# A change to a kernel

A Trainium2 kernel in Tile. Each change is traced through the code before it is run; then its result is given, and at the end why.

## The reference

~~~python
import jax, jax.numpy as jnp
from jax import lax
import numpy as np
D_MODEL = 2048
BATCH = 1
SEQ = 256
DEPTH = 1
DEC_BATCH = 8
DEC_SEQ = 4
PAST_LEN = 2048
PAGE_SIZE = 128
D_MIX = D_MODEL
D_CONV = D_MIX // 2
N_CONV_HEADS = 4
D_POOL = D_MIX - D_CONV
N_POOL_GROUPS = 4
POOL_GROUP_W = D_POOL // N_POOL_GROUPS
POOL_WINDOWS = (2, 4, 8, 16)
POOL_MAX = 16
CONV_W = 31
D_FF = 4 * D_MODEL
D_IN = 2 * D_CONV + D_POOL
EPS = 1e-6
kernel_name = "hymba_style_conformer_conv_multiscale_pool_decoder_step"
def rmsnorm(x, g):
    xf = x.astype(jnp.float32)
    y = xf * lax.rsqrt(jnp.mean(xf * xf, axis=-1, keepdims=True) + EPS)
    return (y * g.astype(jnp.float32)).astype(x.dtype)
def layernorm(x, g, b):
    xf = x.astype(jnp.float32)
    mu = jnp.mean(xf, axis=-1, keepdims=True)
    var = jnp.mean(jnp.square(xf - mu), axis=-1, keepdims=True)
    y = (xf - mu) * lax.rsqrt(var + EPS)
    return (y * g.astype(jnp.float32) + b.astype(jnp.float32)).astype(x.dtype)
def depthwise_causal_conv(u_ext, w, b):
    c = u_ext.shape[-1]
    y = lax.conv_general_dilated(
        u_ext, w[:, None, :].astype(u_ext.dtype), window_strides=(1,), padding="VALID",
        dimension_numbers=("NWC", "WIO", "NWC"), feature_group_count=c)
    return y + b
def multiscale_pool(z_ext, pos0):
    bsz, L, _ = z_ext.shape
    H = POOL_MAX - 1
    T = L - H
    zf = z_ext.astype(jnp.float32).reshape(bsz, L, N_POOL_GROUPS, POOL_GROUP_W)
    cs = jnp.concatenate([jnp.zeros_like(zf[:, :1]), jnp.cumsum(zf, axis=1)], axis=1)
    win = jnp.array(POOL_WINDOWS, dtype=jnp.int32)
    hi = H + 1 + jnp.arange(T, dtype=jnp.int32)
    lo = hi[:, None] - win[None, :]
    g_idx = jnp.arange(N_POOL_GROUPS)[None, :]
    s = cs[:, hi] - cs[:, lo, g_idx]
    pos = pos0 + jnp.arange(T, dtype=jnp.int32)
    cnt = jnp.minimum(win[None, :], pos[:, None] + 1).astype(jnp.float32)
    d = s / cnt[None, :, :, None] - zf[:, H:]
    return d.astype(z_ext.dtype)
def trunk_layer(x, hist_conv, hist_pool, pos0, norm1_g, w_in, b_in, conv_w, conv_b,
                ln_g, ln_b, pool_w, pool_scale, w_out, norm2_g, w_ff1, w_ff2):
    bsz, T, _ = x.shape
    h = rmsnorm(x, norm1_g)
    proj = jnp.einsum("btd,de->bte", h, w_in) + b_in
    a, gate, z = proj[..., :D_CONV], proj[..., D_CONV:2 * D_CONV], proj[..., 2 * D_CONV:]
    u = a * jax.nn.sigmoid(gate)
    u_ext = jnp.concatenate([hist_conv.astype(u.dtype), u], axis=1)
    c = jax.nn.silu(layernorm(depthwise_causal_conv(u_ext, conv_w, conv_b), ln_g, ln_b))
    z_ext = jnp.concatenate([hist_pool.astype(z.dtype), z], axis=1)
    d = multiscale_pool(z_ext, pos0)
    p = jnp.einsum("btgc,gce->btge", d, pool_w).reshape(bsz, T, D_POOL) * pool_scale
    mix = jnp.concatenate([c, p], axis=-1)
    x = x + jnp.einsum("btm,md->btd", mix, w_out)
    h2 = rmsnorm(x, norm2_g)
    f = jnp.square(jax.nn.relu(jnp.einsum("btd,df->btf", h2, w_ff1)))
    x = x + jnp.einsum("btf,fd->btd", f, w_ff2)
    return x, u_ext[:, -(CONV_W - 1):], z_ext[:, -(POOL_MAX - 1):]
def setup_inputs(seed: int = 0) -> dict:
    key = jax.random.key(seed)
    ks = jax.random.split(key, 20)
    n = jax.random.normal
    f32 = jnp.float32
    return {
        "x_prompt": n(ks[0], (BATCH, SEQ, D_MODEL), f32),
        "x_sample": n(ks[1], (DEC_BATCH, DEC_SEQ, D_MODEL), f32),
        "state_conv": 0.5 * n(ks[2], (DEPTH, DEC_BATCH, CONV_W - 1, D_CONV), f32),
        "state_pool": n(ks[3], (DEPTH, DEC_BATCH, POOL_MAX - 1, D_POOL), f32),
        "norm1_g": 1.0 + 0.02 * n(ks[4], (DEPTH, D_MODEL), f32),
        "w_in": n(ks[5], (DEPTH, D_MODEL, D_IN), f32) * D_MODEL ** -0.5,
        "b_in": 0.02 * n(ks[6], (DEPTH, D_IN), f32),
        "conv_w": n(ks[7], (DEPTH, CONV_W, D_CONV), f32) * CONV_W ** -0.5,
        "conv_b": 0.02 * n(ks[8], (DEPTH, D_CONV), f32),
        "ln_g": 1.0 + 0.02 * n(ks[9], (DEPTH, D_CONV), f32),
        "ln_b": 0.02 * n(ks[10], (DEPTH, D_CONV), f32),
        "pool_w": n(ks[11], (DEPTH, N_POOL_GROUPS, POOL_GROUP_W, POOL_GROUP_W), f32) * POOL_GROUP_W ** -0.5,
        "pool_scale": 1.0 + 0.1 * n(ks[12], (DEPTH, D_POOL), f32),
        "w_out": n(ks[13], (DEPTH, D_MIX, D_MODEL), f32) * D_MIX ** -0.5,
        "norm2_g": 1.0 + 0.02 * n(ks[14], (DEPTH, D_MODEL), f32),
        "w_ff1": n(ks[15], (DEPTH, D_MODEL, D_FF), f32) * D_MODEL ** -0.5,
        "w_ff2": n(ks[16], (DEPTH, D_FF, D_MODEL), f32) * D_FF ** -0.5,
        "norm_f": 1.0 + 0.02 * n(ks[17], (D_MODEL,), f32),
    }
def reference(x_prompt, x_sample, state_conv, state_pool, norm1_g, w_in, b_in, conv_w, conv_b,
              ln_g, ln_b, pool_w, pool_scale, w_out, norm2_g, w_ff1, w_ff2, norm_f):
    xp, xs = x_prompt, x_sample
    conv_p, pool_p, conv_s, pool_s = [], [], [], []
    zc = jnp.zeros((BATCH, CONV_W - 1, D_CONV), x_prompt.dtype)
    zp = jnp.zeros((BATCH, POOL_MAX - 1, D_POOL), x_prompt.dtype)
    for l in range(DEPTH):
        params = (norm1_g[l], w_in[l], b_in[l], conv_w[l], conv_b[l], ln_g[l], ln_b[l],
                  pool_w[l], pool_scale[l], w_out[l], norm2_g[l], w_ff1[l], w_ff2[l])
        xp, cp, pp = trunk_layer(xp, zc, zp, 0, *params)
        xs, cs_, ps_ = trunk_layer(xs, state_conv[l], state_pool[l], PAST_LEN, *params)
        conv_p.append(cp); pool_p.append(pp); conv_s.append(cs_); pool_s.append(ps_)
    y_prompt = rmsnorm(xp, norm_f)
    y_sample = rmsnorm(xs, norm_f)
    new_conv_prompt = jnp.stack(conv_p, axis=0)
    new_pool_prompt = jnp.stack(pool_p, axis=0)
    new_conv_sample = jnp.stack(conv_s, axis=0)
    new_pool_sample = jnp.stack(pool_s, axis=0)
    return (y_prompt, y_sample, new_conv_prompt, new_pool_prompt, new_conv_sample, new_pool_sample)
_drawn_inputs = setup_inputs
def setup_inputs(seed=0):
    import zlib
    import numpy as np
    out = dict(_drawn_inputs(seed))
    spreads = {}
    factors = {'conv_b': 3.792, 'ln_g': 6.448, 'ln_b': 7.948, 'norm2_g': 3.435, 'norm_f': 2.812}
    for name, (base, spread) in spreads.items():
        noise = np.random.default_rng([zlib.crc32(name.encode()), seed]).standard_normal(out[name].shape)
        drawn = base * np.exp(spread * noise) if base else spread * noise
        out[name] = __import__('jax').numpy.asarray(drawn.astype(out[name].dtype))
    for name, factor in factors.items():
        out[name] = (out[name] * factor).astype(out[name].dtype)
    return out
~~~

## The kernel

This version passes the check below.

~~~python
import itertools
from contextlib import ExitStack, contextmanager
import concourse.bass as bass
import concourse.tile as tile
from concourse import mybir
from concourse._compat import with_exitstack
from concourse.masks import make_identity
F32 = mybir.dt.float32
F32R = mybir.dt.float32r
AF = mybir.ActivationFunctionType
ALU = mybir.AluOpType
AX = mybir.AxisListType
PSUM = bass.MemoryType.PSUM
P = 128
D = 2048
SEQ = 256
NB, NS = 8, 4
T = SEQ + NB * NS
TB = T // 3
DC = DP = 1024
DFF = 8192
CW = 31
CH = CW - 1
PH = 15
EPS = 1e-6
KT = D // P
N8 = DC // P
WINDOWS = (2, 4, 8, 16)
FCH = 2048
US = CH + NS
UO = CH + SEQ
UL = UO + NB * US
ZS = PH + NS
ZO = PH + SEQ
ZL = ZO + NB * ZS
LATER = 1000000
SEQUENCE = [("conv", 0), ("conv", 1), ("conv", 2), ("conv", 3)]
for _g in range(4):
    SEQUENCE += [("pool", 3 - _g), ("conv", 4 + _g)]
GROUPS = (3, 2, 1, 0)
def weight_blocks():
    for kind, i in SEQUENCE:
        cols = (i * P, DC + i * P) if kind == "conv" else (2 * DC + 2 * i * P, 2 * DC + (2 * i + 1) * P)
        for r in range(0, D, 1024):
            yield "w_in", r, cols
    yield "pool_w", 0, (0, P)
    for r in (DC, 0):
        for c in range(0, D, 256):
            yield "w_out", r, (c, c + P)
    for ch in range(0, DFF, FCH):
        for c in range(ch, ch + FCH, 256):
            for r in range(0, D, 1024):
                yield "w_ff1", r, (c, c + P)
        for c in range(0, D, 256):
            for r in range(ch, ch + FCH, 1024):
                yield "w_ff2", r, (c, c + P)
SHARE = {"first": 2, "second": 4, "conv": 7, "pool": 5, "pool_w": 3, "w_out": 6}
VEC = (("norm1_g", 16), ("b_in", 24), ("conv_b", 8), ("ln_g", 8), ("ln_b", 8), ("pool_scale", 8), ("norm2_g", 16), ("norm_f", 16))
OFF, NV = {}, 0
for _k, _n in VEC:
    OFF[_k] = NV
    NV += _n
CWO = NV
NV += N8 * CW
@with_exitstack
def trunk_kernel(ctx: ExitStack, tc: tile.TileContext, io):
    nc = tc.nc
    const = ctx.enter_context(tc.tile_pool(name="const", bufs=1))
    rowp = ctx.enter_context(tc.tile_pool(name="rowp", bufs=4))
    wraw = ctx.enter_context(tc.tile_pool(name="wraw", bufs=3))
    wspl = ctx.enter_context(tc.tile_pool(name="wspl", bufs=4))
    actp = ctx.enter_context(tc.tile_pool(name="actp", bufs=40))
    tmpp = ctx.enter_context(tc.tile_pool(name="tmpp", bufs=8))
    prdp = ctx.enter_context(tc.tile_pool(name="prdp", bufs=2))
    acc = ctx.enter_context(tc.tile_pool(name="acc", bufs=4, space=PSUM))
    cvp = ctx.enter_context(tc.tile_pool(name="cvp", bufs=2, space=PSUM))
    msp = ctx.enter_context(tc.tile_pool(name="msp", bufs=2, space=PSUM))
    seen = {}
    def nm(s):
        seen[s] = seen.get(s, 0) + 1
        return f"{s}{seen[s]}"
    @contextmanager
    def later(by=LATER):
        tc.cur_priority += by
        yield
        tc.cur_priority -= by
    def row(name):
        return rowp.tile([P, T], F32, name=nm(name), tag="row")
    def act(name, **kw):
        return actp.tile([P, T], F32R, name=nm(name), **(kw or {"tag": "act"}))
    def tmp(name, n=T, tag="tmp", bufs=6):
        return tmpp.tile([P, n], F32, name=nm(name), tag=tag, bufs=bufs)
    def ms(name, n=512):
        return msp.tile([P, n], F32, name=nm(name), tag="ms", padded_shape=[P, 512])
    def f32(t):
        return t[:].bitcast(F32)
    def samples(ap, n):
        return ap.rearrange("p (b t) -> p b t", t=n)
    vec = const.tile([P, NV], F32, name="vec")
    xT = const.tile([P, KT, T], F32, name="xT")
    u_all = const.tile([P, N8, UL], F32, name="u_all")
    z_all = const.tile([P, N8, ZL], F32, name="z_all")
    def v(key, j):
        return vec[:, OFF[key] + j : OFF[key] + j + 1]
    blocks = iter(range(io["w"].shape[0]))
    def load(cuts=((0, 8),), x_cuts=()):
        raw = wraw.tile([P, 8, 256], F32, name=nm("wr"), tag="wr")
        src = io["w"][next(blocks)]
        for j, (k0, k1) in enumerate(cuts):
            if j < len(x_cuts):
                a, b = x_cuts[j]
                nc.sync.dma_start(xT[:, a:b, :], io["xT"][:, a:b, :])
            nc.sync.dma_start(raw[:, k0:k1, :], src[:, k0:k1, :])
        return raw
    nc.sync.dma_start(vec[:, 0:CWO], io["vec"][:, 0:CWO])
    raw0 = load(((0, 2), (2, 4), (4, 8)), ((0, 2), (2, 4), (4, 8)))
    raw1 = load(((0, 4), (4, 8)), ((8, 12), (12, 16)))
    nc.sync.dma_start(vec[:, CWO:NV], io["vec"][:, CWO:NV])
    ones = const.tile([P, P], F32, name="ones")
    nc.vector.memset(ones, 1.0)
    few = const.tile([P, 1], F32, name="few")
    def load_table(func, src):
        nc.scalar.activation(few[: src.shape[0], :], src, func)
    load_table(AF.Sqrt, ones[:, 0:1])
    warm = ms("warm")
    for j in range(10):
        nc.tensor.matmul(warm[:, 0:P], ones, ones, start=True, stop=True)
    ident = const.tile([TB, TB], F32, name="ident")
    make_identity(nc, ident)
    rcnt = const.tile([P, PH], F32, name="rcnt")
    for t in range(PH):
        nc.gpsimd.memset(rcnt[:, t : t + 1], 1.0 / (t + 1))
    nc.gpsimd.memset(u_all[:, :, 0:CH], 0.0)
    def rsqrt_rows(total, scale, after=None):
        pt = ms("pt", 3)
        for j in range(3):
            nc.tensor.matmul(pt[:TB, j : j + 1], total[:, j * TB : (j + 1) * TB], ones[:, 0:1], start=True, stop=True)
        s = [const.tile([TB, 3], F32, name=nm("st")) for _ in range(4)]
        nc.vector.tensor_scalar(s[0], pt[:TB, 0:3], scale, EPS, op0=ALU.mult, op1=ALU.add)
        nc.scalar.activation(s[1], s[0], AF.Sqrt)
        if after is not None:
            load_table(after, s[1][:, 0:1])
        nc.vector.reciprocal(s[2], s[1])
        nc.vector.tensor_tensor(s[3], s[2], s[2], op=ALU.mult)
        nc.vector.scalar_tensor_tensor(out=s[3], in0=s[3], scalar=-0.5, in1=s[0], op0=ALU.mult, op1=ALU.mult)
        nc.vector.scalar_tensor_tensor(out=s[2], in0=s[3], scalar=1.5, in1=s[2], op0=ALU.add, op1=ALU.mult)
        dg = tmp("dg")
        for j in range(3):
            nc.vector.tensor_scalar(dg[:TB, j * TB : (j + 1) * TB], ident, s[2][:, j : j + 1], None, op0=ALU.mult)
        pr = ms("pr")
        nc.tensor.matmul(pr[:, :T], ones[:TB, :], dg[:TB, :], start=True, stop=True)
        return pr
    turn = {"n": 0}
    def split(raw, share=0, cut=4):
        parts = []
        for h in range(2):
            hi = wspl.tile([P, 4, 256], F32R, name=nm("whi"), tag="whi")
            lo = wspl.tile([P, 4, 256], F32R, name=nm("wlo"), tag="wlo")
            turn["n"] += share
            eng = nc.gpsimd if turn["n"] >= 8 else nc.vector
            turn["n"] %= 8
            for k in range(0, 4, cut):
                src = raw[:, 4 * h + k : 4 * h + k + cut, :]
                nc.scalar.copy(hi[:, k : k + cut, :], src)
                eng.tensor_tensor(lo[:, k : k + cut, :], src, hi[:, k : k + cut, :].bitcast(F32), op=ALU.subtract)
            parts.append((hi, lo))
        def get(k, m):
            hi, lo = parts[k // 4]
            return hi[:, k % 4, m * P : (m + 1) * P], lo[:, k % 4, m * P : (m + 1) * P]
        return get
    def gemm(banks, rhs, m_outer=False):
        n = len(rhs)
        gets = ready.pop()
        order = [(k, m) for k in range(n) for m in range(len(banks))]
        if m_outer:
            order.sort(key=lambda km: km[1])
        for k, m in order:
            (xh, xl), b = rhs[k], banks[m][:, :T]
            wh, wl = gets[k // 8](k % 8, m)
            nc.tensor.matmul(b, wh, xh, start=k == 0, stop=False)
            nc.tensor.matmul(b, wh, xl, start=False, stop=False)
            nc.tensor.matmul(b, wl, xh, start=False, stop=k == n - 1)
        ready.extend(itertools.islice(weights, 1))
    def bank2():
        return [acc.tile([P, 512], F32, name=nm("ac"), tag="ac") for _ in range(2)]
    hx = []
    for k in range(KT):
        hh, hl = act("hh"), act("hl")
        nc.scalar.activation(hh, xT[:, k, :], AF.Copy, scale=v("norm1_g", k))
        nc.vector.scalar_tensor_tensor(out=hl, in0=xT[:, k, :], scalar=v("norm1_g", k), in1=f32(hh), op0=ALU.mult, op1=ALU.subtract)
        hx.append((hh, hl))
    korder = [2 * g + m for g in GROUPS for m in range(2)]
    def weight_groups():
        yield [split(raw0, SHARE["first"], 2), split(raw1, SHARE["first"])]
        for j, (kind, _) in enumerate(SEQUENCE[1:]):
            yield [split(load(), SHARE[kind if j else "second"]) for _ in range(2)]
        getp = split(load(), SHARE["pool_w"])
        for g in GROUPS:
            yield [lambda k, m, g=g: getp(2 * g + k, m)]
        for _ in range(8):
            get = split(load(), SHARE["w_out"])
            yield [lambda k, m, get=get: get(korder[k], m)]
        for _ in range(8):
            yield [split(load())]
        for _ in range(2 * DFF // 256):
            yield [split(load()) for _ in range(2)]
    weights = weight_groups()
    ready = [next(weights)]
    ssx = row("ssx")
    scratch = z_all[:].rearrange("p k t -> p (k t)")[:, 0 : 5 * 2 * T].rearrange("p (n k t) -> p n k t", n=5, t=T)
    tot = [scratch[:, 0], scratch[:, 1]]
    used = [False, False]
    for q in range(8):
        xq = xT[:, 2 * q : 2 * q + 2, :]
        a = 0 if q in (0, 2, 4) else 1
        dst = scratch[:, 2 if a == 0 else 3 + q % 2] if used[a] else tot[a]
        if a == 0:
            nc.gpsimd.tensor_tensor(dst, xq, xq, op=ALU.mult)
        else:
            nc.scalar.activation(dst, xq, AF.Square)
        if used[a]:
            (nc.vector if a else nc.gpsimd).tensor_tensor(tot[a], tot[a], dst, op=ALU.add)
        used[a] = True
    nc.vector.tensor_tensor(tot[1], tot[1], tot[0], op=ALU.add)
    nc.vector.tensor_tensor(ssx, tot[1][:, 0, :], tot[1][:, 1, :], op=ALU.add)
    nc.gpsimd.memset(z_all[:, :, 0:PH], 0.0)
    rb = row("rb")
    cs = []
    sum_c = row("sum_c")
    def conv_pair(i):
        nc.sync.dma_start(u_all[:, i, UO:UL], io["hist_c"][:, i, :])
        bk = bank2()
        gemm(bk, hx)
        if i == 0:
            nc.scalar.copy(rb, rsqrt_rows(ssx, 1.0 / D, AF.Sigmoid)[:, :T])
        up = u_all[:, i, 0:UO]
        us = samples(u_all[:, i, UO:UL], US)
        ta, tg = tmp("ta"), tmp("tg")
        nc.vector.tensor_tensor(tg, bk[1][:, :T], rb, op=ALU.mult)
        nc.vector.tensor_tensor(ta, bk[0][:, :T], rb, op=ALU.mult)
        nc.scalar.activation(tg, tg, AF.Sigmoid, bias=v("b_in", 8 + i))
        if i == N8 - 1:
            load_table(AF.Sqrt, tg[:, 0:1])
        for out, a, b in ((up[:, CH:UO], ta[:, :SEQ], tg[:, :SEQ]), (us[:, :, CH:US], samples(ta[:, SEQ:T], NS), samples(tg[:, SEQ:T], NS))):
            nc.vector.scalar_tensor_tensor(out=out, in0=a, scalar=v("b_in", i), in1=b, op0=ALU.add, op1=ALU.mult)
        c = actp.tile([P, T], F32, name=nm("c"), tag="c", bufs=8)
        with later():
            pc = cvp.tile([P, SEQ], F32, name=nm("pc"), tag="cv", padded_shape=[P, 512])
            cwv = vec[:, CWO + i * CW : CWO + (i + 1) * CW]
            nc.vector.tensor_scalar(pc, up[:, 0:SEQ], cwv[:, 0:1], v("conv_b", i), op0=ALU.mult, op1=ALU.add)
            for w in range(1, CW):
                dst = pc if w < CW - 1 else c[:, 0:SEQ]
                nc.vector.scalar_tensor_tensor(out=dst, in0=up[:, w : w + SEQ], scalar=cwv[:, w : w + 1], in1=pc, op0=ALU.mult, op1=ALU.add)
            prd = prdp.tile([P, NB, NS, CW], F32, name=nm("prd"), tag="prd", padded_shape=[P, NB, NS, CW])
            for t in range(NS):
                nc.gpsimd.tensor_tensor(prd[:, :, t, :], us[:, :, t : t + CW], cwv[:, None, :].to_broadcast([P, NB, CW]), op=ALU.mult)
            cso = c[:, SEQ:T]
            nc.vector.tensor_reduce(samples(cso, NS), prd, axis=AX.X, op=ALU.add)
            nc.scalar.activation(cso, cso, AF.Identity, bias=v("conv_b", i))
            if i == 0:
                nc.gpsimd.tensor_copy(sum_c, c)
            else:
                nc.gpsimd.tensor_tensor(sum_c, sum_c, c, op=ALU.add)
        cs.append(c)
    dd = {}
    def pool_group(g):
        nc.sync.dma_start(z_all[:, 2 * g : 2 * g + 2, ZO:ZL], io["hist_p"][:, 2 * g : 2 * g + 2, :])
        bk = bank2()
        gemm(bk, hx)
        for m in range(2):
            i = 2 * g + m
            z = z_all[:, i, :]
            zs = samples(z[:, ZO:ZL], ZS)
            tz = tmp("tz", T, "tz", 2)
            nc.vector.tensor_tensor(tz, bk[m][:, :T], rb, op=ALU.mult)
            nc.scalar.activation(z[:, PH:ZO], tz[:, 0:SEQ], AF.Identity, bias=v("b_in", 16 + i))
            nc.scalar.activation(zs[:, :, PH:ZS], samples(tz[:, SEQ:T], NS), AF.Identity, bias=v("b_in", 16 + i))
            s, w = z, 1
            while w < WINDOWS[g]:
                s2 = tmp("s", ZL, "s", 4)
                nc.gpsimd.tensor_tensor(s2[:, 2 * w - 1 :], s[:, 2 * w - 1 :], s[:, w - 1 : ZL - w], op=ALU.add)
                s, w = s2, 2 * w
            d = tmp("d")
            ss = samples(s[:, ZO:ZL], ZS)
            nc.vector.scalar_tensor_tensor(
                out=d[:, w - 1 : SEQ], in0=s[:, PH + w - 1 : ZO], scalar=1.0 / w, in1=z[:, PH + w - 1 : ZO], op0=ALU.mult, op1=ALU.subtract
            )
            nc.vector.scalar_tensor_tensor(
                out=samples(d[:, SEQ:T], NS), in0=ss[:, :, PH:], scalar=1.0 / w, in1=zs[:, :, PH:], op0=ALU.mult, op1=ALU.subtract
            )
            e = tmp("e", PH, "e", 2)
            nc.vector.tensor_tensor(e[:, 0 : w - 1], s[:, PH : PH + w - 1], rcnt[:, 0 : w - 1], op=ALU.mult)
            nc.vector.tensor_tensor(d[:, 0 : w - 1], e[:, 0 : w - 1], z[:, PH : PH + w - 1], op=ALU.subtract)
            dh, dl = act("dh", tag="p", bufs=16), act("dl", tag="p", bufs=16)
            nc.scalar.copy(dh, d)
            nc.vector.tensor_tensor(dl, d, f32(dh), op=ALU.subtract)
            dd[i] = (dh, dl)
    for kind, i in SEQUENCE:
        (conv_pair if kind == "conv" else pool_group)(i)
    with later(2 * LATER):
        nc.sync.dma_start(io["u_out"], u_all[:, :, UO - CH : UL])
        nc.sync.dma_start(io["z_out"], z_all[:, :, ZO - PH : ZL])
    mixp = {}
    for g in GROUPS:
        bk = bank2()
        gemm(bk, [dd[2 * g], dd[2 * g + 1]])
        for m in range(2):
            i = 2 * g + m
            mh, ml = act("ph"), act("pl")
            nc.scalar.activation(mh, bk[m][:, :T], AF.Copy, scale=v("pool_scale", i))
            nc.vector.scalar_tensor_tensor(out=ml, in0=bk[m][:, :T], scalar=v("pool_scale", i), in1=f32(mh), op0=ALU.mult, op1=ALU.subtract)
            mixp[i] = (mh, ml)
    pmean = ms("pmean")
    nc.tensor.matmul(pmean[:, :T], ones, sum_c, start=True, stop=True)
    mean = row("mean")
    nc.scalar.mul(mean, pmean[:, :T], 1.0 / DC)
    ssc = row("ssc")
    for i in range(N8):
        nc.vector.tensor_tensor(cs[i], cs[i], mean, op=ALU.subtract)
        if i == 0:
            nc.scalar.activation(ssc, cs[i], AF.Square)
        else:
            q = tmp("q")
            nc.scalar.activation(q, cs[i], AF.Square)
            nc.vector.tensor_tensor(ssc, ssc, q, op=ALU.add)
    rl = rsqrt_rows(ssc, 1.0 / DC, AF.Silu)
    mixc = []
    for i in range(N8):
        n = tmp("n")
        nc.vector.tensor_tensor(n, cs[i], rl[:, :T], op=ALU.mult)
        mh, ml = act("mh"), act("ml")
        cc = tmp("cc")
        nc.scalar.activation(cc, n, AF.Silu, bias=v("ln_b", i), scale=v("ln_g", i))
        nc.scalar.copy(mh, cc)
        nc.vector.tensor_tensor(ml, cc, f32(mh), op=ALU.subtract)
        mixc.append((mh, ml))
    for g in range(8):
        bk = bank2()
        gemm(bk, [mixp[k] for k in korder])
        for m in range(2):
            nc.vector.tensor_tensor(xT[:, 2 * g + m, :], xT[:, 2 * g + m, :], bk[m][:, :T], op=ALU.add)
    x1 = []
    ss2 = row("ss2")
    for g in range(8):
        bk = bank2()
        gemm(bk, mixc)
        for m in range(2):
            k = 2 * g + m
            xk = xT[:, k, :]
            nc.vector.tensor_tensor(xk, xk, bk[m][:, :T], op=ALU.add)
            kw = {"tag": "p", "bufs": 16} if k < 8 else {"tag": "c", "bufs": 8} if k >= 12 else {}
            ah, al = act("ah", **kw), act("al", **kw)
            nc.scalar.activation(ah, xk, AF.Copy, scale=v("norm2_g", k))
            nc.vector.scalar_tensor_tensor(out=al, in0=xk, scalar=v("norm2_g", k), in1=f32(ah), op0=ALU.mult, op1=ALU.subtract)
            x1.append((ah, al))
            if k == 0:
                nc.scalar.activation(ss2, xk, AF.Square)
            else:
                q = tmp("q")
                nc.scalar.activation(q, xk, AF.Square)
                nc.gpsimd.tensor_tensor(ss2, ss2, q, op=ALU.add)
    r2 = row("r2")
    ssf = row("ssf")
    for ch in range(DFF // FCH):
        fx = []
        for g in range(FCH // 256):
            bk = bank2()
            gemm(bk, x1)
            if ch == 0 and g == 0:
                nc.scalar.copy(r2, rsqrt_rows(ss2, 1.0 / D)[:, :T])
            for m in range(2):
                t = tmp("t")
                nc.vector.scalar_tensor_tensor(out=t, in0=bk[m][:, :T], scalar=0.0, in1=r2, op0=ALU.max, op1=ALU.mult)
                f = tmp("f")
                nc.scalar.activation(f, t, AF.Square)
                fh, fl = act("fh"), act("fl")
                nc.scalar.copy(fh, f)
                nc.vector.tensor_tensor(fl, f, f32(fh), op=ALU.subtract)
                fx.append((fh, fl))
        last = ch == DFF // FCH - 1
        for g in range(8):
            bk = bank2()
            gemm(bk, fx, m_outer=last and g == 7)
            for m in range(2):
                k = 2 * g + m
                xk = xT[:, k, :]
                nc.vector.tensor_tensor(xk, xk, bk[m][:, :T], op=ALU.add)
                if last:
                    if k == 0:
                        nc.scalar.activation(ssf, xk, AF.Square)
                    else:
                        q = tmp("q")
                        nc.scalar.activation(q, xk, AF.Square)
                        nc.vector.tensor_tensor(ssf, ssf, q, op=ALU.add)
                    nc.scalar.activation(xk, xk, AF.Copy, scale=v("norm_f", k))
    rf = rsqrt_rows(ssf, 1.0 / D)
    for k0, n in ((0, 2), (2, 4), (6, 4), (10, 4), (14, 2)):
        xk = xT[:, k0 : k0 + n, :]
        nc.vector.tensor_tensor(xk, xk, rf[:, None, :T].to_broadcast([P, n, T]), op=ALU.mult)
        nc.sync.dma_start(io["yT"][:, k0 : k0 + n, :], xk)
def kernel(**inputs):
    import numpy as np
    import concourse.bacc as _bacc
    import concourse.tile as _tile
    from concourse import mybir as _mybir
    from concourse.bass_utils import run_bass_kernel_spmd as _run
    a = {k: np.asarray(x) for k, x in inputs.items()}
    def cols(x):
        return x.reshape(-1, P).T
    def history(x, room):
        h = x.shape[1]
        x = np.pad(x, ((0, 0), (0, NS), (0, 0))).reshape(NB, room, N8, P)
        return x.transpose(3, 2, 0, 1).reshape(P, N8, NB * room)
    def block(name, row, cols):
        w = a[name].reshape(-1, a[name].shape[-1])[row : row + 1024]
        w = np.concatenate([w[:, c : c + P] for c in cols], axis=1)
        return w.reshape(8, P, 256).transpose(1, 0, 2)
    conv_w = a["conv_w"][0].reshape(CW, N8, P).transpose(2, 1, 0).reshape(P, N8 * CW)
    x = np.concatenate([a["x_prompt"].reshape(SEQ, D), a["x_sample"].reshape(NB * NS, D)])
    arrays = {
        "vec": np.concatenate([cols(a[k].reshape(-1)) for k, _ in VEC] + [conv_w], axis=1),
        "xT": x.T.reshape(KT, P, T).transpose(1, 0, 2),
        "hist_c": history(a["state_conv"][0], US),
        "hist_p": history(a["state_pool"][0], ZS),
        "w": np.stack([block(*b) for b in weight_blocks()]),
    }
    arrays = {f"in_{k}": np.ascontiguousarray(x) for k, x in arrays.items()}
    outs = {"yT": (P, KT, T), "u_out": (P, N8, UL - UO + CH), "z_out": (P, N8, ZL - ZO + PH)}
    nc = _bacc.Bacc("TRN2", target_bir_lowering=False, num_devices=1)
    io = {k[3:]: nc.dram_tensor(k, x.shape, _mybir.dt.from_np(x.dtype), kind="ExternalInput").ap() for k, x in arrays.items()}
    for k, shape in outs.items():
        io[k] = nc.dram_tensor(f"out_{k}", shape, F32, kind="ExternalOutput").ap()
    with _tile.TileContext(nc, schedule_with_timeline_sim=True) as tc:
        trunk_kernel(tc, io)
    r = _run(nc, [arrays], core_ids=[0]).results[0]
    y = r["out_yT"].transpose(1, 0, 2).reshape(D, T).T
    def state(x, h):
        x = x.transpose(2, 1, 0).reshape(-1, N8 * P)
        return x[None, None, :h], x[h:].reshape(1, NB, h + NS, N8 * P)[:, :, NS:]
    cp, cs = state(r["out_u_out"], CH)
    pp, ps = state(r["out_z_out"], PH)
    return tuple(np.ascontiguousarray(o) for o in (y[:SEQ].reshape(1, SEQ, D), y[SEQ:].reshape(NB, NS, D), cp, pp, cs, ps))
~~~

## The check

Each version is built for the chip and then run in the instruction-level simulator with its race detector on. The run must end, and the outputs must be finite and agree with the reference within bounds. A version can fail by a data race, a semaphore race, a deadlock, NaN or inf, wrong values, a read of memory that it has not written, or a refusal by the build. The simulator fills memory that was never written with NaN and refuses most reads of bytes that still belong to an earlier tile. Tile gives a tile its slot at its first write; tiles of one tag take their slots in the order in which the code first writes them, while other ready work may be reordered; a deadlock over slots is found when the kernel is built.

## Change 1, to the kernel above

~~~diff
--- before.py
+++ after.py
@@ -131,10 +131,11 @@
     for t in range(PH):
         nc.gpsimd.memset(rcnt[:, t : t + 1], 1.0 / (t + 1))
     nc.gpsimd.memset(u_all[:, :, 0:CH], 0.0)
-    def rsqrt_rows(total, scale, after=None):
+    def rsqrt_rows(parts, scale, after=None):
         pt = ms("pt", 3)
         for j in range(3):
-            nc.tensor.matmul(pt[:TB, j : j + 1], total[:, j * TB : (j + 1) * TB], ones[:, 0:1], start=True, stop=True)
+            for n, t in enumerate(parts):
+                nc.tensor.matmul(pt[:TB, j : j + 1], t[:, j * TB : (j + 1) * TB], ones[:, 0:1], start=n == 0, stop=n == len(parts) - 1)
         s = [const.tile([TB, 3], F32, name=nm("st")) for _ in range(4)]
         nc.vector.tensor_scalar(s[0], pt[:TB, 0:3], scale, EPS, op0=ALU.mult, op1=ALU.add)
         nc.scalar.activation(s[1], s[0], AF.Sqrt)
@@ -206,7 +207,6 @@
             yield [split(load()) for _ in range(2)]
     weights = weight_groups()
     ready = [next(weights)]
-    ssx = row("ssx")
     scratch = z_all[:].rearrange("p k t -> p (k t)")[:, 0 : 5 * 2 * T].rearrange("p (n k t) -> p n k t", n=5, t=T)
     tot = [scratch[:, 0], scratch[:, 1]]
     used = [False, False]
@@ -222,7 +222,6 @@
             (nc.vector if a else nc.gpsimd).tensor_tensor(tot[a], tot[a], dst, op=ALU.add)
         used[a] = True
     nc.vector.tensor_tensor(tot[1], tot[1], tot[0], op=ALU.add)
-    nc.vector.tensor_tensor(ssx, tot[1][:, 0, :], tot[1][:, 1, :], op=ALU.add)
     nc.gpsimd.memset(z_all[:, :, 0:PH], 0.0)
     rb = row("rb")
     cs = []
@@ -232,7 +231,7 @@
         bk = bank2()
         gemm(bk, hx)
         if i == 0:
-            nc.scalar.copy(rb, rsqrt_rows(ssx, 1.0 / D, AF.Sigmoid)[:, :T])
+            nc.scalar.copy(rb, rsqrt_rows([tot[1][:, 0, :], tot[1][:, 1, :]], 1.0 / D, AF.Sigmoid)[:, :T])
         up = u_all[:, i, 0:UO]
         us = samples(u_all[:, i, UO:UL], US)
         ta, tg = tmp("ta"), tmp("tg")
@@ -322,8 +321,9 @@
         else:
             q = tmp("q")
             nc.scalar.activation(q, cs[i], AF.Square)
-            nc.vector.tensor_tensor(ssc, ssc, q, op=ALU.add)
-    rl = rsqrt_rows(ssc, 1.0 / DC, AF.Silu)
+            if i < N8 - 1:
+                nc.vector.tensor_tensor(ssc, ssc, q, op=ALU.add)
+    rl = rsqrt_rows([ssc, q], 1.0 / DC, AF.Silu)
     mixc = []
     for i in range(N8):
         n = tmp("n")
@@ -356,9 +356,10 @@
             if k == 0:
                 nc.scalar.activation(ss2, xk, AF.Square)
             else:
-                q = tmp("q")
-                nc.scalar.activation(q, xk, AF.Square)
-                nc.gpsimd.tensor_tensor(ss2, ss2, q, op=ALU.add)
+                q2 = tmp("q")
+                nc.scalar.activation(q2, xk, AF.Square)
+                if k < KT - 1:
+                    nc.gpsimd.tensor_tensor(ss2, ss2, q2, op=ALU.add)
     r2 = row("r2")
     ssf = row("ssf")
     for ch in range(DFF // FCH):
@@ -367,7 +368,7 @@
             bk = bank2()
             gemm(bk, x1)
             if ch == 0 and g == 0:
-                nc.scalar.copy(r2, rsqrt_rows(ss2, 1.0 / D)[:, :T])
+                nc.scalar.copy(r2, rsqrt_rows([ss2, q2], 1.0 / D)[:, :T])
             for m in range(2):
                 t = tmp("t")
                 nc.vector.scalar_tensor_tensor(out=t, in0=bk[m][:, :T], scalar=0.0, in1=r2, op0=ALU.max, op1=ALU.mult)
@@ -389,12 +390,13 @@
                     if k == 0:
                         nc.scalar.activation(ssf, xk, AF.Square)
                     else:
-                        q = tmp("q")
-                        nc.scalar.activation(q, xk, AF.Square)
-                        nc.vector.tensor_tensor(ssf, ssf, q, op=ALU.add)
+                        qf = tmp("q")
+                        nc.scalar.activation(qf, xk, AF.Square)
+                        if k < KT - 1:
+                            nc.vector.tensor_tensor(ssf, ssf, qf, op=ALU.add)
                     nc.scalar.activation(xk, xk, AF.Copy, scale=v("norm_f", k))
-    rf = rsqrt_rows(ssf, 1.0 / D)
-    for k0, n in ((0, 2), (2, 4), (6, 4), (10, 4), (14, 2)):
+    rf = rsqrt_rows([ssf, qf], 1.0 / D)
+    for k0, n in ((0, 1), (1, 2), (3, 4), (7, 4), (11, 3), (14, 2)):
         xk = xT[:, k0 : k0 + n, :]
         nc.vector.tensor_tensor(xk, xk, rf[:, None, :T].to_broadcast([P, n, T]), op=ALU.mult)
         nc.sync.dma_start(io["yT"][:, k0 : k0 + n, :], xk)
~~~

### Trace

1. Hunks in order.
- `rsqrt_rows` takes a list `parts`. Each column of `pt` (tag `ms`, one PSUM bank) becomes an accumulation over the parts.
- `ssx = row("ssx")` is removed, so tag `row` (4 slots) loses one tile.
- The add that folded `tot[1][:, 0, :]` and `tot[1][:, 1, :]` into `ssx` is removed.
- `conv_pair(0)` passes the two `tot[1]` halves, which are views of `z_all`.
- Layer norm: the add for i = 7 is dropped, and `q` goes in as the second part.
- Second norm: `q` becomes `q2`, the add for k = 15 is dropped, and `q2` goes in.
- Final norm: the same with `qf`.
- The output pieces become (0,1), (1,2), (3,4), (7,4), (11,3), (14,2).

2. Accumulation in `pt`. With two parts, column j gets `start=True, stop=False` and then `start=False, stop=True`. For j = 0 the first matmul clears the bank's bits in the written quadrants (96 partitions, three quadrants) and overwrites column 0. The second finds that bit set and adds. At j = 1 the start clears the bits again, but the PSUM page of the Trainium skill says that only bits are cleared, not data, so finished column 0 stays. No group is open while another starts, because j is the outer loop. Column 2 closes the same way. `pt[:TB, 0:3]` is read after all six matmuls. This is sound.

3. Operands of the new matmuls. The stationary side is `t[:, j*96:(j+1)*96]`, 128 partitions by 96 fp32 columns with unit step. The moving side is `ones[:, 0:1]`, fp32. `tot[1][:, 0, :]` is an SBUF view of shape [128, 288], so the three slices 0:96, 96:192 and 192:288 fit. `q`, `q2` and `qf` are F32 [128, 288]. These are legal.

4. Who writes the bytes of `tot[1]` before the matmuls read them? T = 256 + 32 = 288. `scratch` is the flat start of `z_all`, split as n = 5, k = 2, t = 288, so one n is 576 elements. `tot[1]` is flat 576 to 1151: half 0 is 576 to 863 and half 1 is 864 to 1151. The q loop writes it first with the Square at q = 1, then adds q = 3, 5, 6, 7. After the loop comes `nc.vector.tensor_tensor(tot[1], tot[1], tot[0], op=ALU.add)`. Those writes are complete and properly named.

5. Does anything write those bytes between that add and the matmul? The next printed statement is `nc.gpsimd.memset(z_all[:, :, 0:PH], 0.0)`. It comes before the loop over `SEQUENCE`, and the `rsqrt_rows` call that reads `tot[1]` is inside `conv_pair(0)`. Before the change, the `ssx` add stood ahead of this memset and was the last reader of scratch. Now the last readers stand behind it.
- ZO = 15 + 256 = 271, and ZL = 271 + 8·19 = 423.
- The memset clears flat 423k to 423k + 14 for k = 0..7.
- k = 0: 0 to 14, in `tot[0]`, already consumed.
- k = 1: 423 to 437, also in `tot[0]` (0 to 575).
- k = 2: 846 to 860, inside half 0 of `tot[1]` (576 to 863).
- k = 3: 1269 to 1283, past `tot[1]`.
So half 0 is zeroed at t = 846 − 576 = 270 through 284, fifteen columns. Half 1 is untouched.

6. Could the scheduler run the matmuls ahead of the memset? Dependencies follow the order of the code: the matmul is a read after the memset's write of overlapping bytes of one tile, so it waits for it. The memset in turn waits for the add into `tot[1]`. The pair is ordered, so this is no race; the zeros are what the matmul reads on every schedule. The bytes are written and belong to the live tile `z_all`, so no NaN and no refused read arises either.

7. Effect. Half 0 holds the squares of the even k-tiles (2q + 0), half 1 those of the odd k-tiles. For columns 270 to 284 the total is only the odd tiles, about 1024 of 2048 squares of unit-normal x. `s[0]` becomes about 0.5 instead of 1, and `rb` is about 1.41 times too large. Column 270 is sample token 14 of 32, and column 284 is token 28. Slice j = 2 covers 192 to 287, so all fifteen sit there. `rb` multiplies both halves of the first projection: `ta`, `tg` and `tz`. Hence `u_all` and `z_all` for sample tokens 14 to 28 are off by tens of per cent. They leave through `u_out` and `z_out` as part of the new sample states and flow into `yT`. The values stay finite, since the sum remains positive.

8. Would a later write restore it? `pool_group(3)` runs after four conv pairs and writes z values only; `rb` is computed once, at i == 0. Nothing recomputes it.

9. Layer-norm parts. `ssc` gets i = 0 and adds i = 1..6; `q` at return is the Square of i = 7. The earlier `for q in range(8)` binds an integer, but the name is rebound to a tile before use. The next tile of tag `tmp` is `dg`, written after `pt` is consumed. `q` is not displaced. Complete.

10. `q2`: k = 1..14 are added into `ss2`, and k = 15 remains in `q2`. Between its write and the call stands only `gemm(bk, x1)`, which allocates `act`-free weight tiles and no `tmp`. The read comes before `dg` and `t`. `qf`: `ssf` sums k = 0..14, and `qf` holds k = 15, squared before `xk` is scaled by `norm_f`. Both are complete.

11. Tag `row`: the order is now `rb`, `sum_c`, `mean`, `ssc`, `ss2`, `r2`, `ssf`. `ss2` takes the slot of `rb`, whose last reader is the last projection. `r2` follows `sum_c`, read by `pmean`. `ssf` follows `mean`, read by the centring. Each release precedes the need in dataflow, so no cycle forms.

12. Output pieces: 0; 1–2; 3–6; 7–10; 11–13; 14–15. Sixteen tiles, each once.

13. Weighing: the only fault is the memset of `z_all[:, :, 0:PH]`, now between the sum and its last reader. It is certain on every schedule, finite and large in fifteen sample columns. The forecast is a completed run with wrong values in the sample outputs.

Verdict before the run: it gives wrong values (chance of passing: 3 in 100).

### Result

The version gave wrong values.

~~~text
output 0 (1, 256, 2048): relative error 2.192e-06 (under 2e-2 is asked for); farthest at (0, 248, 696): -2.4908950328826904 for -2.49092435836792
output 1 (8, 4, 2048): relative error 1.117e-01 (under 2e-2 is asked for); farthest at (6, 2, 1002): -0.6213999390602112 for -2.6693053245544434
output 2 (1, 1, 30, 1024): relative error 9.221e-07 (under 2e-2 is asked for); farthest at (0, 0, 4, 426): -2.6963133811950684 for -2.696319341659546
output 3 (1, 1, 15, 1024): relative error 8.336e-07 (under 2e-2 is asked for); farthest at (0, 0, 2, 225): -2.6266510486602783 for -2.626657724380493
output 4 (1, 8, 30, 1024): relative error 1.285e-01 (under 2e-2 is asked for); farthest at (0, 3, 28, 854): -4.5799241065979 for -3.020765781402588
output 5 (1, 8, 15, 1024): relative error 1.474e-01 (under 2e-2 is asked for); farthest at (0, 6, 13, 650): -6.161893844604492 for -4.122656345367432
~~~

## Trying a fix

Step 5 found it: the memset of `z_all[:, :, 0:PH]` zeroes columns 270 to 284 of `tot[1][:, 0, :]`. Outputs 1, 4 and 5 fail at 0.1117, 0.1285 and 0.1474, while prompt outputs 0, 2 and 3 agree. The memset must follow the `pt` matmuls but precede `pool_group(3)`.

~~~diff
--- before.py
+++ after.py
@@ -223,5 +223,4 @@
         used[a] = True
     nc.vector.tensor_tensor(tot[1], tot[1], tot[0], op=ALU.add)
-    nc.gpsimd.memset(z_all[:, :, 0:PH], 0.0)
     rb = row("rb")
     cs = []
@@ -233,4 +232,5 @@
         if i == 0:
             nc.scalar.copy(rb, rsqrt_rows([tot[1][:, 0, :], tot[1][:, 1, :]], 1.0 / D, AF.Sigmoid)[:, :T])
+            nc.gpsimd.memset(z_all[:, :, 0:PH], 0.0)
         up = u_all[:, i, 0:UO]
         us = samples(u_all[:, i, UO:UL], US)
~~~

The memset now comes after the six first-norm matmuls in program order, so it waits for the read of the bytes that it clears, and `rb` sees whole sums. It still precedes every pool read of the left padding, and no conv pair touches `z_all`. No tile or slot is added. The new wait of GpSimd on TensorE closes no cycle, since those matmuls need only sums already issued. A fault hidden in the later norms is the small remaining risk. Chance of passing: 94 in 100.

The patched version passed the check.

The pass confirms that the memset's early place was the fault. The wait that it adds is for reads that need the data, so this cures the fault and keeps all of change 1. Neither hunk was tested alone, and the patched version was not run on a chip. The forecast's "no conv pair touches `z_all`" is false: `conv_pair(0)` reads it through `tot[1]` and now clears its padding.

## Why change 1 failed

Tile's dependency tracking keeps the code's order between overlapping accesses to one tile; it cannot know that a view used as scratch still holds live sums when the code clears it. Before the change, the add into `ssx` read both halves of `tot[1]` ahead of the memset and left the sum in a tile of its own. A chip would be harmed too, since the ordered program itself zeroes live data.

The trace in hindsight. Step 5 decided it, by listing the memset's flat ranges against `tot[1]`; step 6 ruled out a race and step 7 named the affected tokens. One slip: step 10 says "stands only `gemm(bk, x1)`", but `r2 = row("r2")`, `ssf = row("ssf")` and `bk = bank2()` stand there too. None takes a `tmp` slot, so its conclusion holds. The clean prompt outputs of the first run bear out the restarted accumulation in `pt` and the split parts for the prompt columns. The patched version keeps those and the new output pieces, and its pass bears them out for the samples in the simulator.

To carry over. When a change drops an intermediate copy and lets a later call read the scratch view directly, compute the flat ranges of every write to the underlying tile between the old reader and the new one.
